# A change to a kernel

A Trainium2 kernel in raw Bass. Each change is traced through the code before it is run; then its result is given, and at the end why.

## The inputs

From the reference program:

~~~python
D_MODEL = 1024
BATCH = 1
SEQ = 256
DEPTH = 1
MIX_WIDTH = D_MODEL
MOBA_HEAD_DIM = 64
MOBA_WIDTH = MIX_WIDTH // 2
MOBA_HEADS = MOBA_WIDTH // MOBA_HEAD_DIM
MOBA_BLOCK = 256
MOBA_TOPK = 3
MOBA_Q_CHUNK = 64
GDN_HEAD_DIM = 128
GDN_WIDTH = MIX_WIDTH - MOBA_WIDTH
GDN_HEADS = GDN_WIDTH // GDN_HEAD_DIM
GDN_CONV = 4
GDN_CHUNK = 64
N_GROUPS = 4
EXPERTS_PER_GROUP = 8
EXPERT_TOPK = 2
EXPERT_FF = D_MODEL // 4
RMS_EPS = 1e-6
IN_SPLITS = (MOBA_WIDTH, MOBA_WIDTH, MOBA_WIDTH, 3 * GDN_WIDTH, GDN_WIDTH, GDN_HEADS, GDN_HEADS)
IN_PROJ_WIDTH = 3 * MOBA_WIDTH + 4 * GDN_WIDTH + 2 * GDN_HEADS
GRID_W = 64
CTX_LEN = 256
HEAD_DIM = 64
A_HEADS = 8
A_KV_HEADS = 2
A_WINDOW = 128
A_BLOCK = 128
B_HEADS = 8
NA_MAX_KH = 8
NA_KW = 16
NA_ROW_BLOCK = 2
A_WIDTH = A_HEADS * HEAD_DIM
A_KV_WIDTH = A_KV_HEADS * HEAD_DIM
B_WIDTH = B_HEADS * HEAD_DIM
MIX_WIDTH_2 = A_WIDTH + B_WIDTH
IN_COLS = A_WIDTH + 2 * A_KV_WIDTH + 3 * B_WIDTH
N_MOD = 6
ROPE_BASE = 10000.0
EPS = 1e-6
def setup_inputs(seed=0):
    out = dict(first_inputs(seed))
    for name, value in second_inputs(seed + 1).items():
        if name != "x":
            out[name + "_2"] = value
    return out
def setup_inputs(seed=0):
    import zlib
    import numpy as np
    out = dict(_drawn_inputs(seed))
    spreads = {}
    factors = {'gdn_norm': 3.549,
     'final_norm': 2.919,
     'b_mod_2': 3.455,
     'norm1_g_2': 6.725,
     'qn_a_2': 8.0,
     'kn_a_2': 8.0,
     'sink_a_2': 8.0,
     'qn_b_2': 8.0,
     'kn_b_2': 8.0,
     'rpb_b_2': 25.646,
     'on_a_2': 13.955,
     'on_b_2': 19.901,
     'norm2_g_2': 3.933}
    for name, (base, spread) in spreads.items():
        noise = np.random.default_rng([zlib.crc32(name.encode()), seed]).standard_normal(out[name].shape)
        drawn = base * np.exp(spread * noise) if base else spread * noise
        out[name] = __import__('jax').numpy.asarray(drawn.astype(out[name].dtype))
    for name, factor in factors.items():
        out[name] = (out[name] * factor).astype(out[name].dtype)
    return out
~~~

## The kernel

This version passes the check below. Parts that the changes do not touch are left out, as marked.

~~~python
from contextlib import ExitStack
import concourse.bass as bass
import numpy as np
from concourse import mybir
F32 = mybir.dt.float32
F32R = mybir.dt.float32r
I32 = mybir.dt.int32
ALU = mybir.AluOpType
ACT = mybir.ActivationFunctionType
AX = mybir.AxisListType.X
P = 128
T = 256
NB = T // P
D = 1024
KD = D // P
EPS = 1e-6
FIRST = 144
HB = 64
BIG = 1e30
MH, MD = 8, 64
GH, GD = 4, 128
# ... lines 22 to 27 left out
EPG = P // SLOTS
ROUNDS = T // SLOTS
PASSES = NE // EPG
GRID = 64
AH, BH, HD = 8, 8, 64
CTX = 256
IN2 = 2304
FFN = 2816
NMOD = 6 * D // 512
SLOT = 2048
NS = 8
# ... lines 39 to 43 left out
MOD_LEVELS, MOD_DELTA, MOD_LAST = (0, 1, 2, 3, 4, 5, 6, 7), (8, 9, 10), 11
MOD_GATES = (4, 5, 10, 11)
CTX_C0, CTX_W = 1280, 128
def constants():
    cols, at = [], {}
# ... lines 49 to 51 left out
        at[name] = (sum(c.shape[1] for c in cols), a.shape[1])
# ... lines 53 to 88 left out
    cos = np.concatenate([np.cos(r), np.cos(r), np.cos(c), np.cos(c)], 1)
    sin = np.concatenate([-np.sin(r), np.sin(r), -np.sin(c), np.sin(c)], 1)
# ... lines 91 to 93 left out
    put("epsq", np.full((P, 1), GD * EPS))
    put("epsk", np.full((P, 1), EPS))
    return np.ascontiguousarray(np.concatenate(cols, 1).astype(np.float32)), at
# ... lines 97 to 103 stand in the diff
def two_blocks(nc, consts, where, i, out):
    with ExitStack() as ctx:
        def sb(name, shape, dt=F32):
            return ctx.enter_context(nc.sbuf_tensor(name, shape, dt))
        def sem(name):
            return ctx.enter_context(nc.semaphore(name))
        C = sb("consts", [P, consts.shape[1]])
# ... lines 111 to 129 stand in the diff
        modA = sb("mod_gains", [P, 3, KD])
        wr = sb("w_route", [P, KD, NR])
        qkn = sb("qk_gains", [P, 4, HD])
        head4 = sb("per_head4", [P, 2, 4])
        sink = sb("sinks", [P, AH])
# ... lines 135 to 140 stand in the diff
            if len(dims) == 1:
                return v
            names = "abcd"[:len(dims)]
            return v.rearrange(f"p ({' '.join(names)}) -> p {' '.join(names)}", **dict(zip(names[1:], dims[1:])))
# ... lines 145 to 154 left out
        BTc, BTx = ar(16420, NB * GH, HB), ar(16932, NB * GH, HB)
        kdec, S1, R = ar(17444, GH, P), ar(17956, GH, P), ar(18468, GH, P)
# ... lines 157 to 164 stand in the diff
        xslot = ar(0, 4, SLOT)
        h2, xT = ar(8192, NB, D), ar(20004, KD, T)
# ... lines 167 to 170 left out
        posall, comball = ar(15872, NB, ROUNDS * NE), ar(16384, NB, ROUNDS * NE)
        ffn_bc, fin_bc = ar(16896, D), ar(17920, D)
        rt = ar(18944, 1024)
        sqc, sqx = ar(8192, NB, D), ar(22180, NB, D)
        xgt, xjunk = ar(25764, 2, 512), ar(24740, 512)
        hnc, hTc = ar(12288, NB, D), ar(22180, KD, T)
        cA = ar(24228, NB, 256)
        cB = ar(20004, NB, 1024)
        cw, cw_ka = ar(16896, KD, CTX_W), ar(10240, KD, 256)
        first_places = {5: (ar(14848, 2, 512), ar(15872, 2, 512)), 6: (ar(20004, 2, 512), ar(21028, 2, 512)),
                        7: (ar(13312, 2, 512), ar(25636, 2, 512))}
# ... lines 182 to 195 stand in the diff
        grows = ar(17444, NB, 512)
        PSV = [ctx.enter_context(nc.psum_tensor(f"psv{n}", [P, 512], F32)) for n in range(3)]
        PSA = [ctx.enter_context(nc.psum_tensor(f"psa{n}", [P, 512], F32)) for n in range(3)]
        PSX = [ctx.enter_context(nc.psum_tensor(f"psx{n}", [P, 512], F32)) for n in range(2)]
        rpb_pad = nc.dram_tensor("rpb_pad", (BH, 1024), F32, kind="Internal").ap()
        out_sum_ready, out_sum_added = sem("out_sum_ready"), sem("out_sum_added")
        tokens_gained = sem("tokens_gained")
        route_gained, logits_ready = map(sem, ("route_gained", "logits_ready"))
        halves_scaled, parts_squared = sem("halves_scaled"), sem("parts_squared")
        s_ident, s_const, s_gain, s_gate, s_rows, s_small, s_wr = map(sem, ("s_ident", "s_const", "s_gain", "s_gate", "s_rows", "s_small", "s_wr"))
        s_x = [sem(f"s_x{b}") for b in range(NB)]
        s_ctx, s_fin_bc, s_ffn_bc, s_out = map(sem, ("s_ctx", "s_fin_bc", "s_ffn_bc", "s_out"))
        s_pad0, s_pad1, s_pad2, s_bias_rows, bias_done = map(sem, ("s_pad0", "s_pad1", "s_pad2", "s_bias_rows", "bias_done"))
        v_ready, v_free, a_ready, a_free = map(sem, ("v_ready", "v_free", "a_ready", "a_free"))
        mod_ready, mod_copied = sem("mod_ready"), sem("mod_copied")
        power_req, power_done, dve_chain, act_chain = map(sem, ("power_req", "power_done", "dve_chain", "act_chain"))
        moe_unit_used, moe_onehots_picked = sem("moe_unit_used"), sem("moe_onehots_picked")
        ctx_landed, ctx_ready, ctx_copied = map(sem, ("ctx_landed", "ctx_ready", "ctx_copied"))
        ctx_a_landed, ctx_a_ready, ctx_a_copied = map(sem, ("ctx_a_landed", "ctx_a_ready", "ctx_a_copied"))
# ... lines 215 to 217 left out
        unit2_landed = [sem(f"unit2_landed{n}") for n in range(NS)]
# ... lines 219 to 223 left out
        corner_zeroed, s_swapped = sem("corner_zeroed"), sem("s_swapped")
        level_masked, moba_values_done, moba_values_copied = map(sem, ("level_masked", "moba_values_done", "moba_values_copied"))
        moba_max_done, moba_exp_done, moba_probs_done, delta_out_done, first_block_done, attention_added = map(
            sem, ("moba_max_done", "moba_exp_done", "moba_probs_done", "delta_out_done", "first_block_done", "attention_added"))
        route_exp_req, route_exp_done, chosen_done, trips_ready = map(
            sem, ("route_exp_req", "route_exp_done", "chosen_done", "trips_ready"))
        moe_onehots_done, moe_tokens_ready, moe_tokens_copied, moe_scatter_ready, moe_scatter_copied, moe_gate_up_done, moe_silu_done, moe_hidden_done, moe_hidden_turned, moe_hidden_copied, moe_down_done, moe_down_copied, moe_sums_ready, moe_sums_added = map(
            sem, ("moe_onehots_done", "moe_tokens_ready", "moe_tokens_copied", "moe_scatter_ready", "moe_scatter_copied", "moe_gate_up_done", "moe_silu_done", "moe_hidden_done", "moe_hidden_turned", "moe_hidden_copied", "moe_down_done",
# ... lines 232 to 237 stand in the diff
        mlp_gate_summed, mlp_up_summed = sem("mlp_gate_summed"), sem("mlp_up_summed")
        mlp_bank_ready, mlp_down_done, mlp_gate_done, mlp_hidden_done, mlp_sum_done, result_done, dbg = map(
            sem, ("mlp_bank_ready", "mlp_down_done", "mlp_gate_done", "mlp_hidden_done", "mlp_sum_done", "result_done", "dbg"))
        ss = col[:, 0:2]
        rstd = col[:, 4:6]
        both_ss, both_rstd = col[:, 0:4], col[:, 4:8]
# ... lines 244 to 260 left out
        den = col[:, 208:240]
        ssn = col[:, 240:304]
        rsn = col[:, 368:432]
# ... lines 264 to 269 stand in the diff
            return ring[:, n % NS, :]
        pre = []
        def unit512(lst, w, c0, ncols=512):
            kk = SLOT // ncols
# ... lines 274 to 278 left out
        for c0 in (1536, 2048, 2560):
            unit512(pre, w_in, c0)
        pre.append((8, w_in[:, 3584:3592].rearrange("(k p) n -> p k n", p=P)))
        for c0 in (1024, 0, 512, 3072):
# ... lines 283 to 287 left out
        w_in2 = i["w_in_2"].rearrange("l d n -> (l d) n")
        NPRE = len(pre)
# ... lines 290 to 296 stand in the diff
        w_gate = i["w_gate"].rearrange("l g e d f -> (l g e) d f")
# ... lines 298 to 303 left out
        def load_first_place(sp, n):
            src = w_up[0:EPG].rearrange("e (p k) f -> p e (k f)", k=KD)
# ... lines 306 to 323 left out
        for c0 in (0, 1280, 768, 1792):
# ... lines 325 to 329 left out
        for n in range(FP):
            unit512(post, wg2, n * 256, 256)
            unit512(post, wu2, n * 256, 256)
            post.append((D, wd2[n * 256:(n + 1) * 256, :].rearrange("(k p) n -> p k n", p=P)))
        def slot_view(n, ncols, src):
            k = src.shape[1]
# ... lines 336 to 341 stand in the diff
        NT = len(tiles2)
# ... lines 343 to 354 left out
        at = {}
        freed, freed2 = [], []
        @block.tensor
        def _(pe):
            def split_product(o, l, r, first, last):
                pe.matmul(o, l[0], r[0], start=first, stop=False)
                pe.matmul(o, l[1], r[0], start=False, stop=False)
                return pe.matmul(o, l[0], r[1], start=False, stop=last)
            nv = na = nu = 0
            def v_bank():
                nonlocal nv
                nv += 1
                if nv > 3:
                    pe.wait_ge(v_free, nv - 3)
                return PSV[(nv - 1) % 3]
            def a_bank():
                nonlocal na
                na += 1
                if na > 3:
                    pe.wait_ge(a_free, na - 3)
                return PSA[(na - 1) % 3]
# ... lines 376 to 437 left out
            def mod_products(n, units, freed):
                if n == 0:
                    pe.wait_ge(csil_done, 1)
                bank = mod_bank
                if n > 0:
                    pe.wait_ge(mod_copied, n)
                for r in range(2):
                    for j in range(4):
                        k = 4 * r + j
                        mm = pe.matmul(bank[32 * j:32 * j + 32, :], csil[:, k, :], units[r][:, j, :],
                                       start=(r == 0), stop=(r == 1))
                mm.then_inc(mod_ready, 1)
                freed.extend([(mod_ready, n + 1)] * 2)
# ... lines 451 to 807 left out
            pe.wait_ge(ctx_landed, 16 * trips)
            ctx_b(PSX[1])
            def unit2(n):
                pe.wait_ge(unit2_landed[n % NS], 16 * (n // NS + 1))
                ncols, src = post[n]
                return slot_view(NPRE + n, ncols, src)
            nu2 = 0
            for b in range(NB):
# ... lines 816 to 859 stand in the diff
                steps = []
                for n in (2 * p, 2 * p + 1):
# ... lines 862 to 864 left out
                    if kind == 1 and h == 0:
                        pe.wait_ge(bias_done, b + 1)
                    bank = SB[n % 4]
                    if kind == 0:
                        r0, ch, kch, qT, kT, kcT = HD * (h // 4), h % 4, 0, qaT, kaT, kcaT
# ... lines 870 to 1027 left out
        def _(sp):
# ... lines 1029 to 1031 left out
            def stream(first, end):
                for n in range(first, end):
                    ncols, src = pre[n]
                    if n >= NS:
                        sp.wait_ge(*freed[n - NS])
                    sp.dma_start(slot_view(n, ncols, src), src).then_inc(unit_landed[n % NS], 16)
            for name, src in (("attn", v("attn_norm").rearrange("l (c p) -> (l c) p", p=P)),
# ... lines 1039 to 1041 left out
                              ("on_b", v("on_b_2").rearrange("l (c p) -> (l c) p", p=P)),
                              ("conv", v("conv_w").rearrange("l i (c p) -> (l i c) p", p=P)),
# ... lines 1044 to 1051 stand in the diff
            sp.dma_start(brow[:], v("b_mod_2").rearrange("l (n c) -> (l n) c", c=P)).then_inc(s_rows, 16)
            stream(2, 4)
            sp.dma_start(C[:, FIRST:], i["consts"][:, FIRST:]).then_inc(s_const, 16)
            sp.dma_start(head4[:, 0, :], v("A_log").broadcast_to((P, 4))).then_inc(s_small, 16)
            sp.dma_start(head4[:, 1, :], v("dt_bias").broadcast_to((P, 4))).then_inc(s_small, 16)
            for n, name in enumerate(("qn_a_2", "kn_a_2", "qn_b_2", "kn_b_2")):
                sp.dma_start(qkn[:, n, :], v(name).broadcast_to((P, HD))).then_inc(s_small, 16)
            sp.dma_start(sink[:], v("sink_a_2").broadcast_to((P, AH))).then_inc(s_small, 16)
            for which in range(2):
                c0 = (2 + 3 * which) * D
# ... lines 1062 to 1113 left out
            with sp.Fori(2, trips) as t:
# ... lines 1115 to 1117 left out
                c0 = sp.snap(first_column, min_val=CTX_C0, max_val=CTX_C0 + (PASSES - 1) * CTX_W)
                for n in range(MU):
                    expert_slot_free(n, t)
                    load_expert_unit(sp, n, e0)
                    if n == 3:
# ... lines 1123 to 1134 stand in the diff
                sp.dma_start(out[0, b * P:(b + 1) * P, half * 512:half * 512 + 512],
                             xres[:, b, half * 512:half * 512 + 512]).then_inc(s_out, 16)
            sp.wait_ge(s_out, 16 * 2 * NB)
        @block.scalar
        def _(act):
            na = 0
            nch = 0
            def link(ins):
                nonlocal nch
                nch += 1
                ins.then_inc(act_chain, 1)
                act.wait_ge(act_chain, nch)
            def a_take():
                nonlocal na
                na += 1
                act.wait_ge(a_ready, na)
                return PSA[(na - 1) % 3]
# ... lines 1152 to 1216 left out
            def x_mod(n):
                act.wait_ge(mod_ready, n + 1)
                if n >= 2:
                    act.wait_ge(v_ready, at["mod", n - 2])
                act.activation(mod_part(n), mod_bank[:], ACT.Copy).then_inc(mod_copied, 1)
# ... lines 1222 to 1305 left out
            def a_out(dsts):
                for dst in dsts:
                    bank = a_take()
                    act.activation(dst, bank[:, 0:dst.shape[1]], ACT.Copy).then_inc(a_free, 1)
# ... lines 1310 to 1353 left out
            def turned_block(dst, b, scale, shift=None):
                bank = a_take()
                for kk in range(4):
                    k = 4 + kk
                    d_, b_ = dst[:, k, b * P:(b + 1) * P], bank[:, kk * P:(kk + 1) * P]
                    if shift is None:
                        ins = act.activation(d_, b_, ACT.Copy, scale=scale[:, k:k + 1])
# ... lines 1361 to 1386 stand in the diff
                    act.wait_ge(values2_copied, k - 1)
                act.activation(sqo[:, k % 2, :, :], PSX[k % 2][:].rearrange("p (c t) -> p c t", c=4),
                               ACT.Square).then_inc(heads_squared, 1)
            def exps2(n):
                SB = at["SB"]
# ... lines 1392 to 1439 left out
        def _(dve):
            nv = nch = nrs = nsq = 0
            vec = nc.vector
            def link(ins):
                nonlocal nch
                nch += 1
                ins.then_inc(dve_chain, 1)
                dve.wait_ge(dve_chain, nch)
            def v_take():
                nonlocal nv
                nv += 1
                dve.wait_ge(v_ready, nv)
                return PSV[(nv - 1) % 3]
            def rsqrt(src, dst, n, scale=None):
                nonlocal nrs
                vec.tensor_scalar(dst, src, 1.0 / n, EPS, ALU.mult, ALU.add).then_inc(power_req, 1)
                nrs += 1
                dve.wait_ge(power_done, nrs)
                if scale is not None:
                    link(vec.tensor_scalar(dst, dst, scale, None, ALU.mult))
# ... lines 1460 to 1485 left out
            def spread(v, n):
                return v.unsqueeze(2).broadcast_to((P, v.shape[1], n))
# ... lines 1488 to 1522 left out
            vec.tensor_tensor(wr[:], wr[:], vc[:, ROWS["ffn"]:ROWS["ffn"] + KD].unsqueeze(2).broadcast_to((P, KD, NR)),
                              ALU.mult).then_inc(route_gained, 1)
# ... lines 1525 to 1550 left out
            def mod_cols(n):
                bank = v_take()
                if n in MOD_GATES:
                    which, half = n // 10, n % 2
                    dve.wait_ge(s_gate, 32)
                    gv = gbc[:, which, half * 512:half * 512 + 512]
                    vec.tensor_tensor(gv, gv, bank[:], ALU.add).then_inc(v_free, 1)
                else:
                    vec.tensor_tensor(modT[:, 4 * n:4 * n + 4, :], bank[:, 0:8].rearrange("p (k r) -> p k r", k=4),
                                      bcol[:, 4 * n:4 * n + 4].unsqueeze(2).broadcast_to((P, 4, 2)),
                                      ALU.add).then_inc(v_free, 1)
# ... lines 1562 to 1813 left out
            def columns_out(bank, c0, n):
                dve.wait_ge(ctx_ready, n)
                vec.tensor_copy(cB[:, :, bass.ds(c0, CTX_W)],
                                bank[:, 0:NB * CTX_W].rearrange("p (b n) -> p b n", b=NB)).then_inc(ctx_copied, 1)
# ... lines 1818 to 1873 left out
            vec.scalar_tensor_tensor(both_rstd[:, 2:4], both_rstd[:, 0:2], EPS, both_ss[:, 2:4],
                                     ALU.mult, ALU.add).then_inc(power_req, 1)
            nrs += 1
            link(vec.tensor_tensor(xgain[:, 1, :], xres[:, 1, :], fin_bc, ALU.mult))
            dve.wait_ge(power_done, nrs)
            for b in range(NB):
# ... lines 1880 to 1922 stand in the diff
                                sn = tabs[:, 2 * gain + 1, b, a_:a_ + 16].unsqueeze(1).broadcast_to((P, nh, 16))
# ... lines 1924 to 1953 stand in the diff
                dve.wait_ge(exps2_done, n + 1)
# ... lines 1955 to 2076 left out
        def _(pool):
            nrs = 0
            pl = nc.gpsimd
            def power(dst):
                nonlocal nrs
                nrs += 1
                pool.wait_ge(power_req, nrs)
                pl.tensor_tensor(dst, dst, c("neghalf")[:, 0:dst.shape[1]], ALU.pow).then_inc(power_done, 1)
# ... lines 2085 to 2095 left out
            for n in range(LEVELS - 1):
                if n == 0:
                    pool.wait_ge(v_free, at["BT"])
                if n >= 2:
                    pool.wait_ge(v_ready, at["W", n - 2])
# ... lines 2101 to 2103 left out
            pl.memset(Y[HB:P].rearrange("p b h j -> p (b h) j")[:, :, 0:HB], 0.0).then_inc(corner_zeroed, 1)
            pool.wait_ge(corner_zeroed, 1)
            power(rsg)
# ... lines 2107 to 2118 stand in the diff
                power(rstd[:, b:b + 1])
_INS = ['x', 'attn_norm', 'w_in', 'conv_w', 'A_log', 'dt_bias', 'gdn_norm', 'w_out', 'ffn_norm', 'w_group',
# ... lines 2121 to 2137 left out
~~~

## The check

Each version is built for the chip and then run in the instruction-level simulator with its race detector on. The run must end, and the outputs must be finite and agree with the reference within bounds. A version can fail by a data race, a semaphore race, a deadlock, NaN or inf, wrong values, a read of memory that it has not written, or a refusal by the build. The simulator fills memory that was never written with NaN and refuses most reads of bytes that still belong to an earlier tile.

## Change 1, to the kernel above

~~~diff
--- before.py
+++ after.py
@@ -97,7 +97,7 @@
 ROWS = {}
 _n = 0
 for _name, _k in (("attn", 8), ("norm1", 8), ("norm2", 8), ("on_a", 4), ("on_b", 4), ("conv", TAPS * GQKV),
-                  ("gdn", 1), ("c", 8), ("c_ctx", 8), ("ffn", 8)):
+                  ("gdn", 1), ("c", 8), ("c_ctx", 8), ("ffn", 8), ("kna", 1), ("qnb", 1), ("knb", 1)):
     ROWS[_name] = _n
     _n += _k
 N_ROWS = _n
@@ -111,19 +111,26 @@
         def c(name):
             a, n = where[name]
             return C[:, a:a + n]
+        with ExitStack() as place:
+            ring_lower = place.enter_context(nc.sbuf_tensor("ring_lower", [P, NS, SLOT], F32R))
         ring = sb("ring", [P, NS, SLOT])
         xres = sb("residual", [P, NB, D])
-        parts, end = {}, 0
-        with ExitStack() as place:
-            for name, first, shape in (("hidden_parts", 2048, [P, 2, 2, 512]), ("unit_parts0", 8192, [P, 2, SLOT]),
-                                       ("unit_parts1", 13824, [P, 2, SLOT]), ("column_parts", 17920, [P, 2, KD, T]),
-                                       ("unit_parts2", 22016, [P, 2, SLOT])):
-                if first > end:
-                    place.enter_context(nc.sbuf_tensor(f"before_{name}", [P, first - end], F32))
-                parts[name] = place.enter_context(nc.sbuf_tensor(name, shape, F32R))
-                end = first + int(np.prod(shape[1:]))
+        parts = {}
+        for group in ((("hidden_parts", 2048, [P, 2, 2, 512]), ("unit_parts0", 8192, [P, 2, SLOT]),
+                       ("unit_parts1", 13824, [P, 2, SLOT]), ("column_parts", 17920, [P, 2, KD, T]),
+                       ("unit_parts2", 22016, [P, 2, SLOT])),
+                      (("token_parts", 2048, [P, 2, NB, KD, P]), ("in2_upper2", 16640, [P, SLOT]),
+                       ("in2_upper1", 22052, [P, SLOT]), ("in2_upper0", 24740, [P, SLOT]))):
+            end = 0
+            with ExitStack() as place:
+                for name, first, shape in group:
+                    if first > end:
+                        place.enter_context(nc.sbuf_tensor(f"before_{name}", [P, first - end], F32))
+                    parts[name] = place.enter_context(nc.sbuf_tensor(name, shape, F32R))
+                    end = first + int(np.prod(shape[1:]))
         hid_parts, col_parts = parts["hidden_parts"], parts["column_parts"]
         unit_parts = [parts[f"unit_parts{n}"] for n in range(3)]
+        token_parts, in2_upper = parts["token_parts"], [parts[f"in2_upper{n}"] for n in range(3)]
         arena = sb("arena", [P, 28836])
         vc = sb("vec_cols", [P, N_ROWS])
         modT = sb("mod_cols", [P, 48, 2])
@@ -135,6 +142,7 @@
         brow = sb("bmod_rows", [6 * KD, P])
         bcol = sb("bmod_cols", [P, 6 * KD])
         col = sb("small", [P, 512])
+        csil = sb("silu_cols", [P, KD, 32])
         def ar(a, *dims):
             n = int(np.prod(dims))
             v = arena[:, a:a + n]
@@ -157,8 +165,7 @@
         o = ar(18980, NB, GH, P)
         mS, mE, mP = ar(20004, 2, 384), ar(20772, 2, 384), ar(21540, 2, 384)
         mixT = ar(22308, 8, T)
-        mp, late_mp = ar(24356, 2, 512), ar(25764, 2, 512)
-        csil = ar(25380, KD, 32)
+        mp = ar(24356, 2, 512)
         rows = ar(25636, P)
         padr = ar(25764, 1024)
         gbc = ar(26788, 2, D)
@@ -182,14 +189,15 @@
         hTx = ar(0, KD, T)
         E2, PT2 = ar(24740, 4, 512), ar(22052, 4, 512)
         sqo, sqs = ar(4096, 2, 4, P), ar(5120, 4, P)
-        oT, h3T = ar(0, KD, T), ar(0, KD, T)
+        oT, h3T = ar(2048, KD, T), ar(0, KD, T)
         hnx = ar(4096, NB, D)
-        xgain = ar(8192, NB, D)
+        xgain = ar(12288, NB, D)
         pA = ar(8192, NB, 768)
         pB = ar(9728, NB, 1536)
         qaT, kaT, qbT, kbT = ar(15360, 4, T), ar(16384, 1, T), ar(16640, 4, T), ar(17664, 4, T)
         kcaT, kcbT = ar(18688, 1, T), ar(18944, 4, T)
-        bias = (ar(6144, BH, T), ar(2048, BH, T))
+        bias = (ar(6144, BH, T), ar(0, BH, T))
+        sq_kca, sq_kcb, sq_rows = ar(16384, NB, 128), ar(15360, NB, 512), ar(14336, NB, 512)
         t0, t1 = ar(12800, 512), ar(13312, 512)
         fhid, fsg = ar(6144, 2, 512), ar(7168, 2, 512)
         tabs = ar(13824, 4, NB, HD)
@@ -232,6 +240,10 @@
                   "moe_down_copied", "moe_sums_ready", "moe_sums_added"))
         scores2_done, exps2_done, turned2_done, probs2_copied, heads_squared = map(sem, ("scores2_done", "exps2_done", "turned2_done", "probs2_copied", "heads_squared"))
         upper_done, lower_done, columns_split = map(sem, ("upper_done", "lower_done", "columns_split"))
+        in2_upper_done, in2_lower_done, in2_unit_used, tokens_upper_done, tokens_split = map(
+            sem, ("in2_upper_done", "in2_lower_done", "in2_unit_used", "tokens_upper_done", "tokens_split"))
+        rows2_squared, rows2_summed, heads_turned, heads_copied = map(
+            sem, ("rows2_squared", "rows2_summed", "heads_turned", "heads_copied"))
         qk2_normed, max2_done, sink_exp_done, probs2_normed, values2_done, values2_copied = map(
             sem, ("qk2_normed", "max2_done", "sink_exp_done", "probs2_normed", "values2_done", "values2_copied"))
         sums2_ready, halves_ready, halves_added = map(sem, ("sums2_ready", "halves_ready", "halves_added"))
@@ -264,6 +276,7 @@
         mxt = col[:, 432:434]
         ss5, rs5 = col[:, 440:444], col[:, 448:452]
         nbeta_swapped = col[:, 464:472]
+        qnb_col = col[:, 472:473]
         part_ss = col[:, 456:464]
         trips_i = sb("trips", [P, 2], I32)
         def slot_of(n):
@@ -290,7 +303,7 @@
         mslot = [(NPRE + n) % NS if n < NS else n for n in range(MU)]
         mod_bank = PSX[1]
         def mod_part(n):
-            return (mp if n < MOD_LAST else late_mp)[:, n % 2, :]
+            return mp[:, n % 2, :] if n < MOD_LAST else t1
         out_banks = (PSA[0], PSA[1], PSA[2], PSX[0])
         def mview(n):
             return ring[:, mslot[n], :] if n < NS else xslot[:, n - NS, :]
@@ -336,6 +349,17 @@
             return ring[:, n % NS, 0:k * ncols].rearrange("p (k n) -> p k n", k=k)
         def value_trips(eng):
             return eng.value_load(trips_i[0:1, 1:2], min_val=PASSES, max_val=PASSES * ROUNDS)
+        NORM_AT = {"kca": (16, 2), "kcb": (0, 8), "ka": (20, 2), "qa": (24, 8), "kb": (40, 8), "qb": (0, 8)}
+        NORMED = {"kca": 1, "kcb": 2, "ka": 3, "qa": 4, "kb": 5, "qb": 6}
+        SQUARED = {"kca": 1, "kcb": 2, "ka": 3, "qa": 4, "kb": 6, "qb": 8}
+        def norm_cols(name):
+            first, nh = NORM_AT[name]
+            return first, 2 * nh
+        IN2 = range(1, 9)
+        def in2_used(n):
+            return (a_ready, at["proj2", (n - 2) // 2 + 1, NB - 1]) if n % 2 == 0 else (in2_unit_used, (n + 1) // 2)
+        def in2_view(v):
+            return v.rearrange("p (k n) -> p k n", k=4)
         tiles2 = [(b, kind, h) for b in range(NB) for kind in range(2)
                   for h in (PAIRS_A if kind == 0 else range(8))]
         TB = (PSV[0], PSV[1])
@@ -816,44 +840,71 @@
                 pe.wait_ge(rows_normed, 4 + b)
                 turn_block(hnx, b)
                 at["t", b] = nv, na
-            for n, (k, ncols) in enumerate(((1, 256), (2, 512), (2, 512), (2, 512), (2, 512))):
-                units = [unit2(nu2 + m) for m in range(k)]
-                for b in range(NB):
-                    if n == 0:
-                        pe.wait_ge(v_free, at["t", b][0])
-                        pe.wait_ge(a_free, at["t", b][1])
-                    bank = a_bank()
-                    for kk in range(KD):
-                        mm = pe.matmul(bank[:, 0:ncols], hTx[:, kk, b * P:(b + 1) * P], units[kk // (KD // k)][:, kk % (KD // k), :],
-                                       start=(kk == 0), stop=(kk == KD - 1))
-                    mm.then_inc(a_ready, 1)
-                    at["proj2", n, b] = na
-                nu2 += k
-                freed2.extend([(a_ready, na)] * k)
-            def turn_heads(src_of, heads):
+            unit_ka = unit2(nu2)
+            nu2 += 1
+            for b in range(NB):
+                pe.wait_ge(v_free, at["t", b][0])
+                pe.wait_ge(a_free, at["t", b][1])
+                bank = a_bank()
+                for kk in range(KD):
+                    mm = pe.matmul(bank[:, 0:256], hTx[:, kk, b * P:(b + 1) * P], unit_ka[:, kk, :],
+                                   start=(kk == 0), stop=(kk == KD - 1))
+                mm.then_inc(a_ready, 1)
+                at["proj2", 0, b] = na
+            freed2.append((a_ready, na))
+            def project_rows(n):
+                nonlocal nu2
+                banks = []
+                for r in range(2):
+                    u_ = 2 * n - 1 + r
+                    pe.wait_ge(in2_lower_done, u_)
+                    w = in2_view(in2_upper[(u_ - 1) % 3][:]), in2_view(ring_lower[:, (NPRE + u_) % NS, :])
+                    for b in range(NB):
+                        if r == 0:
+                            if n == 1:
+                                pe.wait_ge(tokens_split, b + 1)
+                            banks.append(a_bank())
+                            at["proj2", n, b] = na
+                        for kk in range(4):
+                            k = 4 * r + kk
+                            mm = split_product(banks[b][:], [token_parts[:, m, b, k, :] for m in range(2)],
+                                               [w_[:, kk, :] for w_ in w], k == 0, k == KD - 1)
+                        if r == 1:
+                            mm.then_inc(a_ready, 1)
+                    if r == 0:
+                        mm.then_inc(in2_unit_used, 1)
+                    nu2 += 1
+                    freed2.append(in2_used(u_))
+            nt = 0
+            def turn_heads(name, src_of, heads):
+                nonlocal nt
+                pe.wait_ge(qk2_normed, NORMED[name])
                 for cp in range(0, len(heads), 2):
-                    bank = v_bank()
+                    nt += 1
+                    if nt > 3:
+                        pe.wait_ge(heads_copied, nt - 3)
                     for m, cc in enumerate(heads[cp:cp + 2]):
                         for b in range(NB):
-                            mm = pe.transpose(bank[:, m * T + b * P:m * T + b * P + P], src_of(b, cc), ident)
-                    mm.then_inc(v_ready, 1)
+                            mm = pe.transpose(PSV[nt % 3][:, m * T + b * P:m * T + b * P + P], src_of(b, cc), ident)
+                    mm.then_inc(heads_turned, 1)
+            project_rows(1)
+            project_rows(2)
+            turn_heads("kca", lambda b, cc: cA[:, b, 0:128], [0])
+            project_rows(3)
+            turn_heads("ka", lambda b, cc: pA[:, b, 512:640], [0])
+            turn_heads("kcb", lambda b, cc: cB[:, b, cc * P:(cc + 1) * P], [0, 1, 2, 3])
             pe.wait_ge(ctx_copied, trips)
-            mod_products(MOD_LAST, [unit2(nu2), unit2(nu2 + 1)], freed2)
+            mod_products(MOD_LAST, [unit2(9), unit2(10)], mod_freed := [])
+            project_rows(4)
             nu2 += 2
-            pe.wait_ge(qk2_normed, 1)
-            turn_heads(lambda b, cc: pA[:, b, 512:640], [0])
-            pe.wait_ge(qk2_normed, 2)
-            turn_heads(lambda b, cc: cA[:, b, 0:128], [0])
-            pe.wait_ge(qk2_normed, 3)
-            turn_heads(lambda b, cc: pA[:, b, cc * P:(cc + 1) * P], [0, 1, 2, 3])
-            pe.wait_ge(qk2_normed, 4)
-            turn_heads(lambda b, cc: pB[:, b, 512 + cc * P:512 + (cc + 1) * P], [0, 1, 2, 3])
+            freed2.extend(mod_freed)
+            turn_heads("qa", lambda b, cc: pA[:, b, cc * P:(cc + 1) * P], [0, 1, 2, 3])
+            pe.wait_ge(heads_copied, nt)
             mod_sums(MOD_LAST)
-            pe.wait_ge(qk2_normed, 5)
-            turn_heads(lambda b, cc: cB[:, b, cc * P:(cc + 1) * P], [0, 1, 2, 3])
-            pe.wait_ge(qk2_normed, 6)
-            turn_heads(lambda b, cc: pB[:, b, cc * P:(cc + 1) * P], [0, 1, 2, 3])
             pe.wait_ge(v_free, nv)
+            turn_heads("kb", lambda b, cc: pB[:, b, 512 + cc * P:512 + (cc + 1) * P], [0, 1, 2, 3])
+            turn_heads("qb", lambda b, cc: pB[:, b, cc * P:(cc + 1) * P], [0, 1, 2, 3])
+            pe.wait_ge(heads_copied, nt)
             pe.wait_ge(a_free, na)
             SB = at["SB"] = (PSA[na % 3], PSA[(na + 2) % 3], PSA[(na + 1) % 3], PSV[2])
             def scores2(p):
@@ -1044,8 +1095,13 @@
                               ("gdn", v("gdn_norm")),
                               ("c", v("c_2").rearrange("l (c p) -> (l c) p", p=P)),
                               ("c_ctx", v("c_ctx_2").rearrange("(c p) -> c p", p=P)),
-                              ("ffn", v("ffn_norm").rearrange("l (c p) -> (l c) p", p=P))):
+                              ("ffn", v("ffn_norm").rearrange("l (c p) -> (l c) p", p=P)),
+                              ("kna", v("kn_a_2")), ("qnb", v("qn_b_2")), ("knb", v("kn_b_2"))):
                 r0 = ROWS[name]
+                if src.shape[1] == HD:
+                    sp.dma_start(rows[r0:r0 + 1, :].rearrange("a (t d) -> a t d", t=2),
+                                 src.unsqueeze(1).broadcast_to((1, 2, HD))).then_inc(s_rows, 16)
+                    continue
                 sp.dma_start(rows[r0:r0 + src.shape[0], :], src).then_inc(s_gain if name == "attn" else s_rows, 16)
                 if name == "attn":
                     stream(0, 2)
@@ -1123,12 +1179,26 @@
                         sp.dma_start(cw, ctx_columns(c0)).then_inc(ctx_landed, 16)
             sp.wait_ge(moe_gate_up_done, trips)
             sp.dma_start(cw, ctx_columns(CTX_C0)).then_inc(ctx_landed, 16)
+            def bias_rows(b):
+                for r2 in range(2):
+                    for odd in range(2):
+                        src = bass.AP(tensor=rpb_pad.tensor, offset=(7 - 2 * b - r2) * GRID + 1024 * odd,
+                                      ap=[[1, GRID], [2048, BH // 2], [1, T]])
+                        p0 = GRID * (r2 ^ odd)
+                        heads = bias[b][p0:p0 + GRID].rearrange("p (m v) t -> p v m t", v=2)[:, odd]
+                        sp.dma_start(heads, src).then_inc(s_bias_rows, 16)
             for n, (ncols, src) in enumerate(post):
                 if n - NS >= len(freed2):
                     return
                 if n >= NS:
                     sp.wait_ge(*freed2[n - NS])
                 sp.dma_start(slot_view(NPRE + n, ncols, src), src).then_inc(unit2_landed[n % NS], 16)
+                if n == NS - 1:
+                    sp.wait_ge(moe_sums_added, 4 * trips)
+                    bias_rows(0)
+                if n == NS:
+                    sp.wait_ge(tokens_split, NB)
+                    bias_rows(1)
             for m in range(2 * NB):
                 b, half = divmod(m, 2)
                 sp.wait_ge(result_done, m + 1)
@@ -1361,26 +1431,76 @@
                     else:
                         ins = act.activation(d_, b_, ACT.Identity, scale=scale[:, k:k + 1], bias=shift[:, k:k + 1])
                 ins.then_inc(a_free, 1)
+            def upper2(n):
+                act.wait_ge(unit2_landed[n % NS], 16 * (n // NS + 1))
+                if n > 3:
+                    act.wait_ge(*in2_used(n - 3))
+                act.activation(in2_upper[(n - 1) % 3][:], slot_of(NPRE + n), ACT.Copy).then_inc(in2_upper_done, 1)
+            def rows_out(n, dsts, squared=None):
+                for b, dst in enumerate(dsts):
+                    bank = a_take()
+                    src = bank[:, 0:dst.shape[1]] if len(dst.shape) == 2 else bank[:].rearrange("p (v c d) -> p v c d", c=4, v=2)
+                    act.activation(dst, src, ACT.Copy).then_inc(a_free, 1)
+                    if squared is not None:
+                        if b == 0:
+                            act.wait_ge(rows2_summed, SQUARED[squared[0]] - 1)
+                        act.wait_ge(a_free, na)
+                        act.activation(sq_rows[:, b, :], squared[1][b], ACT.Square).then_inc(rows2_squared, 1)
+            nt = 0
+            def heads_out(dst, scale=None):
+                nonlocal nt
+                chunks = dst.shape[1]
+                for cp in range(0, chunks, 2):
+                    nt += 1
+                    act.wait_ge(heads_turned, nt)
+                    w_ = min(2, chunks - cp)
+                    bank = PSV[nt % 3][:, 0:w_ * T].rearrange("p (k t) -> p k t", k=w_)
+                    if scale is None:
+                        ins = act.activation(dst[:, cp:cp + w_, :], bank, ACT.Copy)
+                    else:
+                        ins = act.activation(dst[:, cp:cp + w_, :], bank, ACT.Copy, scale=scale)
+                    ins.then_inc(heads_copied, 1)
+            def gain_col(name):
+                return vc[:, ROWS[name]:ROWS[name] + 1]
             context_out(1)
+            act.wait_ge(parts_squared, 4 * trips + 2)
+            upper2(1)
             for b in range(NB):
                 turned_block(hTx, b, modA[:, 0, :], modT[:, 0:KD, 0])
-            for b in range(NB):
-                for r2 in range(2):
-                    for odd in range(2):
-                        src = bass.AP(tensor=rpb_pad.tensor, offset=(7 - 2 * b - r2) * GRID + 1024 * odd,
-                                      ap=[[1, GRID], [2048, BH // 2], [1, T]])
-                        p0 = GRID * (r2 ^ odd)
-                        heads = bias[b][p0:p0 + GRID].rearrange("p (m v) t -> p v m t", v=2)[:, odd]
-                        act.dma_start(heads, src).then_inc(s_bias_rows, 16)
+                act.wait_ge(a_free, na)
+                act.wait_ge(v_free, at["t", b][0])
+                act.activation(token_parts[:, 0, b], hTx[:, :, b * P:(b + 1) * P], ACT.Copy).then_inc(tokens_upper_done, 1)
+            act.wait_ge(ctx_ready, trips)
+            upper2(2)
+            upper2(3)
+            act.wait_ge(ctx_a_copied, NB)
+            act.activation(sq_kca[:], cA[:, :, 0:128], ACT.Square).then_inc(rows2_squared, 1)
+            act.wait_ge(ctx_copied, trips)
+            act.activation(sq_kcb[:], cB[:, :, 0:512], ACT.Square).then_inc(rows2_squared, 1)
+            for b in range(NB):
+                bank = a_take()
+                act.activation(pA[:, b, 512:768], bank[:, 0:256], ACT.Copy).then_inc(a_free, 1)
+            act.wait_ge(a_free, na)
+            act.activation(sq_rows[:, :, 0:128], pA[:, :, 512:640], ACT.Square).then_inc(rows2_squared, 1)
+            upper2(4)
+            rows_out(1, [pA[:, b, 0:512].rearrange("p (c v d) -> p v c d", c=4, v=2) for b in range(NB)],
+                     ("qa", [pA[:, b, 0:512] for b in range(NB)]))
+            upper2(5)
+            upper2(6)
+            rows_out(2, [pB[:, b, 512:1024] for b in range(NB)], ("kb", [pB[:, b, 512:1024] for b in range(NB)]))
+            upper2(7)
+            heads_out(kcaT, gain_col("kna"))
+            upper2(8)
+            rows_out(3, [pB[:, b, 0:512] for b in range(NB)], ("qb", [pB[:, b, 0:512] for b in range(NB)]))
+            heads_out(kaT)
+            heads_out(kcbT, gain_col("knb"))
+            act.wait_ge(qk2_normed, NORMED["qa"])
+            x_mod(MOD_LAST)
             act.wait_ge(first_block_done, NB)
-            a_out([pA[:, b, 512:768] for b in range(NB)])
-            for b in range(NB):
-                bank = a_take()
-                act.activation(pA[:, b, 0:512].rearrange("p (c v d) -> p v c d", c=4, v=2),
-                               bank[:].rearrange("p (v c d) -> p v c d", c=4, v=2), ACT.Copy).then_inc(a_free, 1)
-            a_out([pB[:, b, c0:c0 + 512] for c0 in (512, 0, 1024) for b in range(NB)])
-            act.wait_ge(parts_squared, 4 * trips + 2)
-            x_mod(MOD_LAST)
+            rows_out(4, [pB[:, b, 1024:1536] for b in range(NB)])
+            heads_out(qaT)
+            heads_out(kbT, gain_col("knb"))
+            heads_out(qbT, qnb_col)
             def head_squares(k):
                 act.wait_ge(values2_done, 8 * (k + 1))
                 if k >= 2:
@@ -1880,43 +2000,34 @@
                 vec.tensor_scalar(hnx[:, b, :], xgain[:, b, :], both_rstd[:, 2 + b:3 + b], None, ALU.mult).then_inc(rows_normed, 1)
             for b in range(NB):
                 turned_block(hTx, b, modA[:, 0, :], modT[:, 0:KD, 0])
-            columns_out(PSX[1], 0, trips)
-            for b in range(NB):
-                vec.tensor_scalar(xres[:, b, :], xgain[:, b, :], both_rstd[:, b:b + 1], None,
-                                  ALU.mult).then_inc(first_block_done, 1)
-            dve.wait_ge(first_block_done, NB)
-            dve.wait_ge(v_free, nv)
-            for n in range(2):
-                gain = qkn[:, n, :]
-                vec.tensor_tensor(tabs[:, 2 * n], c("cos").rearrange("p (b d) -> p b d", b=NB),
-                                  gain.unsqueeze(1).broadcast_to((P, NB, HD)), ALU.mult)
-                for w_ in range(2):
-                    def part(v_, w__):
-                        return v_.rearrange("p (u w s) -> p u w s", u=2, w=2)[:, :, w__, :]
-                    for b in range(NB):
-                        ins = vec.tensor_tensor(part(tabs[:, 2 * n + 1, b, :], w_), part(c("sin")[:, b * HD:(b + 1) * HD], w_),
-                                                part(gain, 1 - w_), ALU.mult)
-            link(ins)
-            def qk_norm(views, a_tiles, gain, rope, scale=None):
-                nh = views[0].shape[1] // HD
+            def lower2(n):
+                dve.wait_ge(in2_upper_done, n)
+                vec.tensor_tensor(ring_lower[:, (NPRE + n) % NS, :], slot_of(NPRE + n), in2_upper[(n - 1) % 3][:],
+                                  ALU.subtract).then_inc(in2_lower_done, 1)
+            def head_sums(name, srcs):
+                nonlocal nrs
+                first, nh = NORM_AT[name]
+                for b, src in enumerate(srcs):
+                    dve.wait_ge(rows2_squared, SQUARED[name] + b)
+                    n = 2 * nh // len(srcs)
+                    vec.tensor_reduce(ssn[:, first + b * n:first + (b + 1) * n], src, AX, ALU.add).then_inc(rows2_summed, 1)
+                dve.wait_ge(rows2_summed, SQUARED[name] + len(srcs) - 1)
+                a_, n = norm_cols(name)
+                vec.tensor_scalar(rsn[:, a_:a_ + n], ssn[:, a_:a_ + n], 1.0 / HD, EPS, ALU.mult, ALU.add).then_inc(power_req, 1)
+                nrs += 1
+                at["power", name] = nrs
+            def by_heads(v, nh):
+                return v.rearrange("p (h d) -> p h d", h=nh)
+            def head_scale(name, views, gain=None):
+                first, nh = NORM_AT[name]
+                dve.wait_ge(power_done, at["power", name])
                 for b in range(NB):
-                    if a_tiles is not None:
-                        dve.wait_ge(a_free, a_tiles[b])
-                    xv = views[b].rearrange("p (h d) -> p h d", h=nh)
-                    tt = t0[:, 0:nh * HD].rearrange("p (h d) -> p h d", h=nh)
-                    link(vec.tensor_tensor(tt, xv, xv, ALU.mult))
-                    link(vec.tensor_reduce(ssn[:, b * nh:(b + 1) * nh], tt, AX, ALU.add))
-                rsqrt(ssn[:, 0:2 * nh], rsn[:, 0:2 * nh], HD, scale)
-                for b in range(NB):
-                    xv = views[b].rearrange("p (h d) -> p h d", h=nh)
-                    tt = t0[:, 0:nh * HD].rearrange("p (h d) -> p h d", h=nh)
-                    ta = t1[:, 0:nh * HD].rearrange("p (h d) -> p h d", h=nh)
-                    link(vec.tensor_tensor(xv, xv, spread(rsn[:, b * nh:(b + 1) * nh], HD), ALU.mult))
-                    if not rope:
-                        ins = vec.tensor_tensor(xv, xv, qkn[:, gain, :].unsqueeze(1).broadcast_to((P, nh, HD)), ALU.mult)
-                    else:
-                        link(vec.tensor_tensor(tt, xv, tabs[:, 2 * gain, b, :].unsqueeze(1).broadcast_to((P, nh, HD)),
-                                               ALU.mult))
+                    xv = by_heads(views[b], nh)
+                    ins = vec.tensor_tensor(xv, xv, spread(rsn[:, first + b * nh:first + (b + 1) * nh], HD), ALU.mult)
+                    if gain is not None:
+                        link(ins)
+                        tt, ta = by_heads(t0[:, 0:nh * HD], nh), by_heads(t1[:, 0:nh * HD], nh)
+                        vec.tensor_tensor(tt, xv, tabs[:, 2 * gain, b, :].unsqueeze(1).broadcast_to((P, nh, HD)), ALU.mult)
                         for u_ in range(2):
                             for w_ in range(2):
                                 a_, o_ = 32 * u_ + 16 * w_, 32 * u_ + 16 * (1 - w_)
@@ -1924,30 +2035,60 @@
                                 ins = vec.tensor_tensor(ta[:, :, a_:a_ + 16], xv[:, :, o_:o_ + 16], sn, ALU.mult)
                         link(ins)
                         ins = vec.tensor_tensor(xv, tt, ta, ALU.add)
-                    if b == 0:
-                        link(ins)
+                        if b == 0:
+                            link(ins)
                 ins.then_inc(qk2_normed, 1)
-            qk_norm([pA[:, b, 512:640] for b in range(NB)], [at["proj2", 0, b] for b in range(NB)], 1, True)
-            dve.wait_ge(qk2_normed, 1)
-            dve.wait_ge(ctx_a_copied, NB)
-            dve.wait_ge(ctx_copied, trips)
-            qk_norm([cA[:, b, 0:128] for b in range(NB)], None, 1, False)
-            dve.wait_ge(qk2_normed, 2)
-            qk_norm([pA[:, b, 0:512] for b in range(NB)], [at["proj2", 1, b] for b in range(NB)], 0, True, 0.125)
-            dve.wait_ge(qk2_normed, 3)
-            qk_norm([pB[:, b, 512:1024] for b in range(NB)], [at["proj2", 2, b] for b in range(NB)], 3, False)
-            dve.wait_ge(qk2_normed, 4)
-            qk_norm([cB[:, b, 0:512] for b in range(NB)], None, 3, False)
-            dve.wait_ge(qk2_normed, 5)
-            qk_norm([pB[:, b, 0:512] for b in range(NB)], [at["proj2", 3, b] for b in range(NB)], 2, False, 0.125)
-            for dst, chunks in ((kaT, 1), (kcaT, 1), (qaT, 4), (kbT, 4), (kcbT, 4), (qbT, 4)):
-                if dst is kcbT:
-                    mod_cols(MOD_LAST)
-                for cp in range(0, chunks, 2):
-                    w_ = min(2, chunks - cp)
-                    bank = v_take()
-                    vec.tensor_copy(dst[:, cp:cp + w_, :],
-                                    bank[:, 0:w_ * T].rearrange("p (k t) -> p k t", k=w_)).then_inc(v_free, 1)
+            for b in range(NB):
+                dve.wait_ge(tokens_upper_done, b + 1)
+                vec.tensor_tensor(token_parts[:, 1, b], hTx[:, :, b * P:(b + 1) * P], token_parts[:, 0, b],
+                                  ALU.subtract).then_inc(tokens_split, 1)
+            lower2(1)
+            columns_out(PSX[1], 0, trips)
+            lower2(2)
+            lower2(3)
+            head_sums("kca", [sq_kca.rearrange("p b (h d) -> p (b h) d", h=2)])
+            head_sums("kcb", [sq_kcb.rearrange("p b (h d) -> p (b h) d", h=8)])
+            for b in range(NB):
+                vec.tensor_scalar(xres[:, b, :], xgain[:, b, :], both_rstd[:, b:b + 1], None,
+                                  ALU.mult).then_inc(first_block_done, 1)
+            dve.wait_ge(first_block_done, NB)
+            head_sums("ka", [sq_rows.rearrange("p b (h d) -> p b h d", d=HD)[:, :, 0:2, :]])
+            lower2(4)
+            dve.wait_ge(v_free, nv)
+            vec.tensor_scalar(qnb_col, vc[:, ROWS["qnb"]:ROWS["qnb"] + 1], 0.125, None, ALU.mult)
+            for n in range(2):
+                gain, by = qkn[:, n, :], (0.125, 1.0)[n]
+                vec.scalar_tensor_tensor(tabs[:, 2 * n], c("cos").rearrange("p (b d) -> p b d", b=NB), by,
+                                         gain.unsqueeze(1).broadcast_to((P, NB, HD)), ALU.mult, ALU.mult)
+                for w_ in range(2):
+                    def part(v_, w__):
+                        return v_.rearrange("p (u w s) -> p u w s", u=2, w=2)[:, :, w__, :]
+                    for b in range(NB):
+                        ins = vec.scalar_tensor_tensor(part(tabs[:, 2 * n + 1, b, :], w_),
+                                                       part(c("sin")[:, b * HD:(b + 1) * HD], w_), by,
+                                                       part(gain, 1 - w_), ALU.mult, ALU.mult)
+            link(ins)
+            head_scale("kca", [cA[:, b, 0:128] for b in range(NB)])
+            head_scale("kcb", [cB[:, b, 0:512] for b in range(NB)])
+            lower2(5)
+            head_scale("ka", [pA[:, b, 512:640] for b in range(NB)], 1)
+            lower2(6)
+            head_sums("qa", [by_heads(sq_rows[:, b, :], 8) for b in range(NB)])
+            lower2(7)
+            dve.wait_ge(qk2_normed, NORMED["ka"])
+            head_scale("qa", [pA[:, b, 0:512] for b in range(NB)], 0)
+            head_sums("kb", [by_heads(sq_rows[:, b, :], 8) for b in range(NB)])
+            lower2(8)
+            head_scale("kb", [pB[:, b, 512:1024] for b in range(NB)])
+            head_sums("qb", [by_heads(sq_rows[:, b, :], 8) for b in range(NB)])
+            def mask_bias(b):
+                mask = c("columns")[:, b * T:(b + 1) * T].unsqueeze(1).broadcast_to((P, BH, T))
+                dve.wait_ge(s_bias_rows, 64 * (b + 1))
+                vec.tensor_tensor(bias[b], bias[b], mask, ALU.add).then_inc(bias_done, 1)
+            mod_cols(MOD_LAST)
+            head_scale("qb", [pB[:, b, 0:512] for b in range(NB)])
+            for b in range(NB):
+                mask_bias(b)
             def norm_probs(n):
                 b, kind, h = tiles2[n]
                 j = stat(n)
@@ -2107,12 +2248,9 @@
             power(rs5[:, 0:2])
             power(rstd)
             power(both_rstd)
-            for nh in (2, 2, 8, 8, 8, 8):
-                power(rsn[:, 0:2 * nh])
-            pool.wait_ge(s_bias_rows, 128)
-            for b in range(NB):
-                mask = c("columns")[:, b * T:(b + 1) * T].unsqueeze(1).broadcast_to((P, BH, T))
-                pl.tensor_tensor(bias[b], bias[b], mask, ALU.add).then_inc(bias_done, 1)
+            for name in ("kca", "kcb", "ka", "qa", "kb", "qb"):
+                first, n = norm_cols(name)
+                power(rsn[:, first:first + n])
             for b in range(NB):
                 power(rs5[:, 2 * b:2 * b + 2])
             for b in range(NB):
~~~

### Trace

1. Hunks in order.
- `ROWS` gains kna, qnb, knb.
- `ring_lower` is placed over `ring`; a second group of views (token_parts, in2_upper0..2) is placed over the arena.
- `csil` becomes its own tensor.
- `late_mp` goes; mod part 11 becomes `t1`.
- `oT` moves to 2048, `xgain` to 12288, `bias[1]` to 0; sq_kca, sq_kcb and sq_rows are new.
- Nine semaphores and `qnb_col` are added, with the NORM_AT, NORMED, SQUARED and in2_used tables.
- PE: split-product projections, and turn_heads on PSV with heads_turned/heads_copied.
- SP: three gain rows, and the bias DMAs moved from ACT.
- ACT: upper parts, squares, head copies.
- DVE: lower parts, sums, scales and the bias mask taken from Pool. Pool keeps the powers.

2. Row counts. The old rows total 8+8+8+4+4+48+1+8+8+8 = 105 and the new 108, within 128 partitions. s_rows now gets 12 row DMAs plus brow, 208 against 160. Its waiter stands in left-out lines; ten names before and thirteen now would fit a wait of 16 times the name count, but this is not shown.

3. Do the new views collide? token_parts is 2048..6144: part 0 at 2048..4096, part 1 at 4096..6144, over `hnx`. Part 1 of block b is written after `tokens_upper_done`, which ACT gives after `a_free` and `v_free` reached block b's turns, so the transposes of hnx[b] have ended. in2_upper0 is 24740..26788 and stops at gbc. in2_upper1, 22052..24100, covers part of hTc, and in2_upper2, 16640..18688, covers cw; both first writes follow `act.wait_ge(ctx_ready, trips)`. kbT and qbT cover in2_upper2 and are written after the turns that follow project_rows(4).

4. xgain, 12288..14336, meets pB[:,1,1024:1536], t0, t1 and tabs. rows_out(4) follows `first_block_done`, and DVE waits for it before tabs. rows_out(2) and (3) end at 12288. The other users of 12288..14336 near the end of the experts stand in left-out lines.

5. Ring units. Unit 1 uses upper 0, unit 2 upper 1, unit 3 upper 2, unit 4 upper 0 after `in2_unit_used` 1. Unit 5 waits for a_ready of proj2 1, unit 8 for in2_unit_used 3. freed2 runs ka, 1..8, 9, 10, in the order of post. Loads 8, 9 and 10 wait for entries 0, 1 and 2; the in-place lower part is consumed before each reload.

6. Can the engines wait in a ring? DVE passes columns_out before ACT needs ctx_copied, and ACT's uppers 2 and 3 precede that wait. ACT rows_out(1) needs rows2_summed 3, given before DVE lower2(4). upper2(7) follows rows_out(2), which needs 5, given before lower2(7). upper2(8) needs turn kca and in2_unit_used 3, covered by lower 5. rows_out(3) needs 7, given before lower2(8). x_mod needs mod_products, which PE issues before project_rows(4). DVE mod_cols needs mod_sums after six heads_copied, all reachable. No cycle appears.

7. PSUM. turn_heads starts at PSV[1] after both blocks' v_free waits. Turns number kca 1, ka 1, kcb 2, qa 2, making 6; PE then waits heads_copied 6 before mod_sums, and v_free before turns 7..10. No bank is shared.

8. Values. Gains move to per-partition columns: partition p carries gain p mod 64, since the row holds the 64 values twice. qa's 0.125 is in tabs 0 and 1, and qb's is in qnb_col. NORM_AT ranges are disjoint except kcb/qb; qb overwrites after DVE waited for qk2_normed 3. Powers are requested in Pool's order. `head_sums("ka", ...)` reduces [P,2,2,64] into [P,4]: the element counts agree; whether the builder wants equal ranks is not shown.

9. Bias memory. bias[0], 6144..8192, is issued after moe_sums_added. bias[1], 0..2048, is hTx: the readers are the ka projection (freed2[0], waited at n = 8) and the splits (`sp.wait_ge(tokens_split, NB)`). The data side is ordered.

10. Bias counting. Does the new wait identify its own rows? `bias_rows(b)` issues four DMAs, each `.then_inc(s_bias_rows, 16)`, so block 0 gives 64 and block 1 another 64 on the same semaphore. SP issues block 0 after load 7 and block 1 after load 8, with waits on freed2[0] and tokens_split only. Nothing waits for block 0's rows to land, so eight DMAs can be in flight.

11. The consumer is `dve.wait_ge(s_bias_rows, 64 * (b + 1))`. For b = 0 the wait is 64. Increments of block 1's DMAs may count towards it: three block 0 DMAs give 48 and one block 1 DMA the last 16. The Trainium skill's page "DMA: Bandwidth & Descriptors" states that completion is not FIFO per issuing engine, and that two DMAs in flight sharing a semaphore let a wait pass early. Being on one SP queue therefore does not by itself make block 0's increments arrive first. The removed Pool code waited for `s_bias_rows, 128`, the full total, which only all eight could meet. The second wait, 128, is still sound.

12. Does another wait save the first? DVE reaches mask_bias(0) after mod_cols and head_scale("qb"), which depend on PE, ACT and loads 9 and 10, none of which waits on the bias DMAs. Taken by itself, the wait at 64 remains ambiguous, and the masking add of bias[0] follows it.

13. Weighing. The unseen s_rows waiter, the reduce shape and xgain's new place are possible faults only. The wait for 64 among 128 concurrent increments is visible in the printed lines and structural, whatever the timing. The forecast is that the race detector reports a semaphore race on s_bias_rows.

Verdict before the run: it fails with a semaphore race (chance of passing: 17 in 100).

### Result

The version read memory that it had not written, or went out of bounds.

~~~text
RuntimeError: Attempt to read data for sbuf tensor arena (id: 26) accessed memory that's potentially conflicting with
  - in2_upper0 (line 129, 
~~~

## Why change 1 failed

Another version passed the same check. Against the failing version:

~~~diff
--- before.py
+++ after.py
@@ -120,7 +120,7 @@
                        ("unit_parts1", 13824, [P, 2, SLOT]), ("column_parts", 17920, [P, 2, KD, T]),
                        ("unit_parts2", 22016, [P, 2, SLOT])),
                       (("token_parts", 2048, [P, 2, NB, KD, P]), ("in2_upper2", 16640, [P, SLOT]),
-                       ("in2_upper1", 22052, [P, SLOT]), ("in2_upper0", 24740, [P, SLOT]))):
+                       ("in2_upper1", 22056, [P, SLOT]), ("in2_upper0", 24736, [P, SLOT]))):
             end = 0
             with ExitStack() as place:
                 for name, first, shape in group:
@@ -180,8 +180,8 @@
         rt = ar(18944, 1024)
         sqc, sqx = ar(8192, NB, D), ar(22180, NB, D)
         xgt, xjunk = ar(25764, 2, 512), ar(24740, 512)
-        hnc, hTc = ar(12288, NB, D), ar(22180, KD, T)
-        cA = ar(24228, NB, 256)
+        hnc, hTc = ar(12288, NB, D), ar(22176, KD, T)
+        cA = ar(24224, NB, 256)
         cB = ar(20004, NB, 1024)
         cw, cw_ka = ar(16896, KD, CTX_W), ar(10240, KD, 256)
         first_places = {5: (ar(14848, 2, 512), ar(15872, 2, 512)), 6: (ar(20004, 2, 512), ar(21028, 2, 512)),
~~~

The cause is the placement of the overlay views. `for name, first, shape in group` puts each view behind a filler of `first - end` floats and assumes that it lands exactly at `first`. Placement evidently rounds to 32 bytes per partition, eight floats. The printed code does not state this; the repair's numbers fit it.

22052 × 4 = 88208 bytes is 2756.5 × 32, so `in2_upper1` starts at 22056 and ends at 24104. The code still records `end` as 24100, so the next filler is 640 floats (2560 bytes, exactly 80 × 32). `in2_upper0` then starts at 24744 and ends at 26792, four floats into `gbc = ar(26788, 2, D)`. `upper2(1)` writes it after the first of the second block's two gates, `gbc[:, 0]` (mod parts 4 and 5), was formed, and a later read through `arena` meets its bytes. The reader is likely `gbc[:, 0, 0:4]`; the message gives no offset.

Hunk 1 chooses 22056 and 24736, both multiples of eight, so `in2_upper0` ends at 26784. Hunk 2 moves `hTc` and `cA` down four floats, so that `cA` ends at 24736 and not inside the view. This is a cure. The addresses are the program's own, so on a chip the first four gate columns would be overwritten too, if `gbc` is the reader (not run).

The trace in hindsight. Step 3 went wrong: "in2_upper0 is 24740..26788 and stops at gbc". It took `first` as the real address for `in2_upper1` and `in2_upper0`, without asking how a filler of 3364 floats (13456 bytes, 420.5 × 32) is placed. The older group was a printed clue: 2048, 8192, 13824, 17920 and 22016 are all multiples of eight, which protected it, while 22052 and 24740 are not. The zero margin to `gbc` called for byte arithmetic.

Steps 10 to 13 forecast a race on `s_bias_rows` as visible and structural, and left 17 in 100 for a pass. The repair shown leaves `dve.wait_ge(s_bias_rows, 64 * (b + 1))` alone, so the passing version has it and the detector accepted it. The prediction about the checker was therefore false. The DMA page says that DMAs in flight on one semaphore can fill each other's count, but here DVE comes to the wait only after load 9 has landed, which SP issued behind all eight.

To carry over. When a second SBUF tensor is laid over an arena by means of filler tensors, check that each start is a multiple of 32 bytes, and carry any rounding through the later starts to the nearest neighbour, above all where the margin is zero.
